# A change to a kernel

A Trainium2 kernel in raw Bass. Each change is traced through the code before it is run; then its result is given, and at the end why.

## The inputs

From the reference program:

~~~python
D_MODEL = 2048
BATCH = 1
SEQ = 256
DEPTH = 1
CTX_LEN = 256
GRID_W = 64
HEAD_DIM = 128
ATT_W = (3 * D_MODEL) // 4
N_Q_HEADS = ATT_W // HEAD_DIM
N_KV_HEADS = 4
Q_PER_KV = N_Q_HEADS // N_KV_HEADS
KV_W = N_KV_HEADS * HEAD_DIM
FNET_W = D_MODEL // 4
N_FNET_GROUPS = 4
FNET_GROUP = FNET_W // N_FNET_GROUPS
ROPE_THETA = 10000.0
ROPE_AXIS_DIM = HEAD_DIM // 2
ROPE_NFREQ = ROPE_AXIS_DIM // 2
Q_BLOCK = 128
EPS = 1e-6
OFF_Q = 0
OFF_K = OFF_Q + ATT_W
OFF_V = OFF_K + KV_W
OFF_ZA = OFF_V + KV_W
OFF_UB = OFF_ZA + ATT_W
OFF_ZB = OFF_UB + FNET_W
OFF_GA = OFF_ZB + FNET_W
OFF_GB = OFF_GA + D_MODEL
IN_W = OFF_GB + D_MODEL
R_ZA = 0
R_UB = OFF_UB - OFF_ZA
R_ZB = OFF_ZB - OFF_ZA
R_GA = OFF_GA - OFF_ZA
R_GB = OFF_GB - OFF_ZA
DEPTH_2 = 2
N_MIXERS = 2
N_SSD_LAYERS = (DEPTH_2 + 1) // 2
N_DSA_LAYERS = DEPTH_2 // 2
DN_ALPHA = (2.0 * DEPTH_2) ** 0.25
DN_BETA = (8.0 * DEPTH_2) ** -0.25
LN_EPS = 1e-5
RMS_EPS = 1e-6
SSD_EXPAND = 2
SSD_D_INNER = SSD_EXPAND * D_MODEL
def setup_inputs(seed=0):
    out = dict(first_inputs(seed))
    for name, value in second_inputs(seed + 1).items():
        if name != "x":
            out[name + "_2"] = value
    return out
def setup_inputs(seed=0):
    import zlib
    import numpy as np
    out = dict(_drawn_inputs(seed))
    spreads = {}
    factors = {'ctx': 3.193,
     'b_ada': 7.295,
     'norm_g': 8.0,
     'q_norm_g': 8.0,
     'k_norm_g': 8.0,
     'final_g': 4.876,
     'ssd_conv_b_2': 5.303,
     'ssd_d_skip_2': 25.742,
     'ssd_norm_g_2': 7.802,
     'dsa_q_norm_g_2': 8.0,
     'dsa_kv_norm_g_2': 8.0}
    for name, (base, spread) in spreads.items():
        noise = np.random.default_rng([zlib.crc32(name.encode()), seed]).standard_normal(out[name].shape)
        drawn = base * np.exp(spread * noise) if base else spread * noise
        out[name] = __import__('jax').numpy.asarray(drawn.astype(out[name].dtype))
    for name, factor in factors.items():
        out[name] = (out[name] * factor).astype(out[name].dtype)
    return out
~~~

## The kernel

This version passes the check below. Parts that the changes do not touch are left out, as marked.

~~~python
from contextlib import ExitStack
import numpy as np
import concourse.bass as bass
from concourse import mybir
F32 = mybir.dt.float32
F32R = mybir.dt.float32r
ALU = mybir.AluOpType
ACT = mybir.ActivationFunctionType
AX_X = mybir.AxisListType.X
ds = bass.ds
P = 128
L = 256
TT = L // P
D = 2048
KD = D // P
CB = 512
EPS = 1e-6
LN_EPS = 1e-5
ROPE_STEPS = 68
HQ, HKV, DH = 12, 4, 128
ATT_SCALE = DH ** -0.5
COL_Q, COL_K, COL_V, COL_ZA, COL_UB, COL_ZB, COL_GA, COL_GB = 0, 1536, 2048, 2560, 4096, 4608, 5120, 7168
# ... lines 23 to 33 left out
T_UNSEEN = T_NEG + 128
T_SEL = T_UNSEEN + 128
# ... lines 36 to 39 left out
T_W = T_DFTC + 256
T_TX = T_ROPE
V_BADA = 0
V_NORM = 48
# ... lines 44 to 49 left out
V_W = 374
RAW = 4
SPLIT = 4
HI2 = 4096
LO = 8192
LO2 = 12288
SPARE = 14336
ZS = LO
# ... lines 58 to 63 stand in the diff
    t[:, T_ID:T_ID + 128] = np.eye(P)
    tri = (i[:, None] <= i[None, :]).astype(np.float32)
    t[:, T_TRI:T_TRI + 384] = np.concatenate([tri, np.ones((P, P)), tri], 1)
    t[:, T_NEG:T_NEG + 128] = np.where(i[None, :] > i[:, None], NEG, 0.0)
    t[:, T_UNSEEN:T_UNSEEN + 128] = np.where(i[None, :] > i[:, None], UNSEEN, 0.0)
    for r in range(4):
        t[r, T_SEL + r % 2] = 1.0
# ... lines 71 to 76 left out
        for tt in range(TT):
# ... lines 78 to 88 left out
        t[:, o + 256:o + 512] = np.sin(th[k * P:(k + 1) * P])
    th = 2 * np.pi * ((i[:, None] * i[None, :]) % P) / P
    ortho = (L * P) ** -0.5
# ... lines 92 to 105 stand in the diff
    blocks("out", 4, 4)
    blocks("ssd_x", 8, 4)
    blocks("ssd_bc", 4, 4)
    blocks("ssd_z", 1, 4)
    blocks("ssd_zo", 7, 8)
    blocks("ssd_out", 4, 1)
    blocks("lat_q", 1, 4)
    blocks("lat_kv", 1, 4, 1, 336)
    blocks("lat_gate0", 2, 4)
    blocks("idx_q", 2, 1)
    blocks("lat_gate", 6, 4)
    for b in range(8):
        tiles.append(("head_q", b, 0, 1, CB))
        tiles.append(("head_kv", b, 0, 4, CB))
    blocks("lat_out", 4, 8)
# ... lines 121 to 138 stand in the diff
        if isinstance(i, int):
            return f(n + step * i)
        return f(n) + i * (f(n + step) - f(n))
    def width(unit):
        return TILES[unit // 2][4]
    BLOCKS = []
    for seg, _, _, _, _ in TILES:
        if seg == "ssd_zo" and all(seg != s for s, _ in BLOCKS):
# ... lines 147 to 153 stand in the diff
                    seg == "in" and b in (1, 5, 6, 7, 8, 9))
                BLOCKS.append((seg, "act" if scalar else "dve"))
    BI = {}
    for n, (seg, _) in enumerate(BLOCKS):
        BI.setdefault(seg, n)
    Z_FREED = sum(1 for seg, who in BLOCKS[:BI["ssd_z"]] if who == "act")
    OUT_FREED = sum(1 for seg, who in BLOCKS[:BI["ssd_z"]] if who == "dve")
# ... lines 161 to 164 left out
    def freed_count(engine, n):
        return sum(1 for _, who in BLOCKS[:n + 1] if who == engine)
    def freed(seg, b=0):
        n = BI[seg]
        if isinstance(b, int):
# ... lines 170 to 177 stand in the diff
        def sem(name):
            return ctx.enter_context(nc.semaphore(name))
        base = (nc.sbuf_base + 31) // 32 * 32
        at = base
        raw = nc.alloc_sbuf_tensor_at("raw", [P, RAW, 4, CB], F32, offset=at)
        at += RAW * 4 * CB * 4
        w_hi = nc.alloc_sbuf_tensor_at("w_hi", [P, SPLIT, 2, CB], F32R, offset=at)
        at += SPLIT * 2 * CB * 4
        w_lo = nc.alloc_sbuf_tensor_at("w_lo", [P, SPLIT, 2, CB], F32R, offset=at)
        at += SPLIT * 2 * CB * 4
        act = nc.alloc_sbuf_tensor_at("act", [P, 2, KD, L], F32R, offset=at)
        actf = nc.alloc_sbuf_tensor_at("actf", [P, 2 * KD * L], F32, offset=at)
        at += 2 * KD * L * 4
        gated = nc.alloc_sbuf_tensor_at("gated", [P, 2, 32, L], F32R, offset=at)
        gatedf = nc.alloc_sbuf_tensor_at("gatedf", [P, 2 * 32 * L], F32, offset=at)
# ... lines 193 to 196 left out
        side = nc.alloc_sbuf_tensor_at("side", [P, 4096], F32, offset=at)
        at += 4096 * 4
        tables = nc.alloc_sbuf_tensor_at("tables", [P, T_W], F32, offset=at)
        at += (T_W * 4 + 31) // 32 * 32
        vec = nc.alloc_sbuf_tensor_at("vec", [P, V_W], F32, offset=at)
# ... lines 202 to 206 left out
        mod = nc.alloc_sbuf_tensor_at("mod", [P, 4, KD], F32, offset=at)
        at += 64 * 4
        sm = nc.alloc_sbuf_tensor_at("sm", [P, 96], F32, offset=at)
        at += 96 * 4
        arena = ctx.enter_context(nc.sbuf_tensor("arena", [P, (at - nc.sbuf_base) // 4], F32))
        ident = tables[:, T_ID:T_ID + 128]
        tx = tables[:, T_TX:T_TX + 1792]
        dtf = gatedf[:, EX:EX + 1792]
        ps = ctx.enter_context(nc.psum_tensor("ps", [P, 8, 512], F32))
        raw_landed = [sem(f"raw_landed{s}") for s in range(RAW)]
# ... lines 217 to 228 stand in the diff
                cols = [COL_K, COL_V, COL_Q, COL_Q + 512, COL_Q + 1024,
                        COL_ZA, COL_ZA + 512, COL_ZA + 1024, COL_ZB, COL_UB]
                return [(0, 4, rows(a["w_in"], k0, cols[b]))]
            if seg in ("gate_a", "gate_b") and j % 3 == 2:
                k0 = 1024 * (seg == "gate_b") + 512 * (j // 3)
                return [(0, 4, rows(a["w_ada"], k0, b * CB + 2 * D))]
            if seg in ("gate_a", "gate_b"):
# ... lines 236 to 270 left out
        def each(engine, turns, body):
            body(0)
            if turns > 1:
                with engine.Fori(1, turns) as i:
                    body(i)
        def last_apart(engine, seg, turns, body):
            after = max(n for n, t in enumerate(TILES) if t[0] == seg) + 1
# ... lines 278 to 297 left out
        S = {n: sem(n) for n in names}
        block = ctx.enter_context(nc.Block())
        @block.sync
# ... lines 301 to 308 stand in the diff
                n0 = FIRST[seg]
                def two(i):
                    for k in range(2):
# ... lines 312 to 319 stand in the diff
            segment("proj", 4, 4)
            segment("out", 4, 4)
            segment("ssd_x", 4, 8)
            segment("ssd_bc", 4, 4)
            for n in range(FIRST["ssd_z"], FIRST["ssd_zo"]):
# ... lines 325 to 331 stand in the diff
                n0 = FIRST["ssd_zo"]
                for j in range(4):
                    load(n0 + j, i, i, 8)
                for t in range(4):
                    out_tile(n0 + 4 + t, i, t, i, 8)
            each(sp, 7, scan_loads)
# ... lines 338 to 349 left out
        def _(e):
            def split(u, i=0, step=0):
                t, h = u // 2, u % 2
                w = width(u)
                if h == 0:
                    e.wait_ge(raw_landed[t % RAW], linear(landed, t, step // 2, i))
                if nth(u) >= SPLIT:
                    e.wait_ge(units_used, linear(lambda v: nth(v) - SPLIT + 1, u, step, i))
                e.activation(w_hi[:, nth(u) % SPLIT, :, :w], raw[:, t % RAW, 2 * h:2 * h + 2, :w],
# ... lines 359 to 365 stand in the diff
            def segment(seg, per, nblocks, epilogue):
                u0 = 2 * FIRST[seg]
                def two(i):
                    for k in range(2):
                        splits(u0 + (k * per * 2) + 4, 2 * per, i, 4 * per)
                        epilogue(2 * i + k, k)
                last_apart(e, seg, nblocks // 2, two)
            def root(out_, in_, ready, value, done):
                e.wait_ge(ready, value)
                e.activation(out_, in_, ACT.Sqrt).then_inc(done, 1)
            vr = side
            n = 0
            def small(dst, src):
                e.dma_start(dst, src).then_inc(S["small_loaded"], 16)
# ... lines 380 to 393 left out
            def rows_in(dst, src):
                e.dma_start(dst, src).then_inc(S["rows_in"], 16)
# ... lines 396 to 399 left out
            rows_in(tables[:, P:T_W], a["tables"][:, P:T_W])
            cols = gated[:, 1, 16:24, :].rearrange("p a b -> p (a b)").rearrange("p (k m) -> p k m", m=P)
            e.wait_ge(S["vec_ready"], 1)
            e.wait_ge(S["c_zero"], 1)
            e.activation(sm[:, 0:32], vec[:, V_C:V_C + 32], ACT.Silu).then_inc(S["silu_c"], 1)
            e.wait_ge(S["silu_c"], 1)
            e.activation(cols[:, :, 0:2], sm[:, 0:32].rearrange("p (j k) -> p k j", j=2),
# ... lines 407 to 443 stand in the diff
                    for tt in range(4 if b == 0 else 2):
                        bank = tt if b == 0 else (0 if b % 2 == 0 else 2) + tt
                        if nrope >= 2:
                            e.wait_ge(S["ss_ready"], nrope - 1)
                        e.activation(side[:, (nrope % 2) * 512:(nrope % 2) * 512 + 512], ps[:, bank, :],
                                     ACT.Square).then_inc(S["sq_ready"], 1)
# ... lines 450 to 453 left out
                elif b == 1:
                    for tt in range(4):
                        e.activation(gatedf[:, LO2 + 2048 + tt * 512:LO2 + 2560 + tt * 512], ps[:, 4 + tt, :],
                                     ACT.Copy).then_inc(act_freed if tt == 3 else S["half_read"], 1)
# ... lines 458 to 461 left out
            for kv in range(HKV):
                e.wait_ge(S["k_turned"], kv + 1)
                e.activation(side[:, kv * 512:(kv + 1) * 512], ps[:, 4 + kv, :], ACT.Copy).then_inc(S["kt_ready"], 1)
# ... lines 465 to 467 left out
            def kv_turn(kv):
# ... lines 469 to 480 left out
                def turn(j):
                    e.wait_ge(S["probs_turned"], 3 * kv + j + 1)
                    e.activation(pt.rearrange("p (b c) -> p b c", b=2), ps[:, 6:8, :], ACT.Copy).then_inc(S["pt_ready"], 1)
                def high(j):
                    e.wait_ge(S["o_gated"], 3 * kv + j + 1)
                    fixed()
                    e.activation(gated[:, 0, ds(3 * kv + j, 1), :],
                                 t0[:, (j % 2) * 256:(j % 2) * 256 + 256].unsqueeze(1), ACT.Copy).then_inc(S["o_hi"], 1)
                e.wait_ge(S["qt_turned"], kv + 1)
                e.activation(qt[:, 0:512], ps[:, 3, :], ACT.Copy).then_inc(S["qt_ready"], 1)
                e.activation(qt[:, 512:768], ps[:, 2, 0:256], ACT.Copy).then_inc(S["qt_ready"], 1)
# ... lines 492 to 506 left out
                e.wait_ge(units_used, ready("in", 6) + 8 * kv)
                for n in range(2):
                    done = act_freed if n == 1 else S["half_read"]
                    if isinstance(kv, int) and kv == 3:
                        e.activation(gatedf[:, HI2 + 3072 + n * 512:HI2 + 3584 + n * 512], ps[:, n, :],
                                     ACT.Copy).then_inc(done, 1)
# ... lines 513 to 609 left out
            def differences(g, lo, n):
# ... lines 611 to 614 left out
                for m in range(lo, lo + n):
# ... lines 616 to 618 left out
                    ins = e.activation(ex[:, o:o + w], rb[:, h * 256 + tt * 128:h * 256 + 256], ACT.Relu,
                                       scale=-1.0, bias=sm[:, 76 + tt * 8 + h:77 + tt * 8 + h])
                    if m % 8 == 7:
                        ins.then_inc(S["diff_ready"], 1)
            def decay(g, n):
                e.wait_ge(S["diff_ready"], 2 * g + n + 1)
                part = ex[:, n * 1536:(n + 1) * 1536]
# ... lines 626 to 636 left out
            def y_scale(g):
                e.wait_ge(S["y_step"], 4 * g + 4)
                for n in range(2):
                    part = tx[:, n * 512:(n + 1) * 512]
                    e.activation(part, part, ACT.Copy, scale=sm[:, 44 + n:45 + n]).then_inc(S["y_ready"], 1)
            def y_high(g, o=0):
                e.wait_ge(S["g_staged"], g + 1)
                for c in range(4):
                    if c % 2 == 0:
                        e.wait_ge(S["y_turned"], 2 * g + 1 + c // 2)
                    e.activation(gated[:, 0, o + c, :], ps[:, 6 + c // 2, (c % 2) * 256:(c % 2) * 256 + 256], ACT.Copy,
                                 scale=sm[:, 72 + c:73 + c]).then_inc(S["y_hi"], 1)
# ... lines 649 to 796 left out
            def heads_turn(t, k, ahead, i, softmax=True, project=True):
# ... lines 798 to 806 left out
                def turn(h):
                    if softmax:
                        e.wait_ge(S["hs_turned"], 4 * (t - 1) + h + 1)
                        e.activation(actf[:, 6912 + (h % 2) * 384:7296 + (h % 2) * 384], ps[:, 6, 0:384],
                                     ACT.Copy).then_inc(S["hs_pt"], 1)
                def high(h):
                    if softmax:
# ... lines 814 to 817 left out
                        e.activation(gated[:, 0, ds(n, 1), :], actf[:, o:o + 256].unsqueeze(1),
                                     ACT.Copy).then_inc(S["ho_hi"], 1)
                def read(part, bank, name):
                    if project:
                        w = actf[:, k * 3072 + part * 1024:k * 3072 + (part + 1) * 1024]
                        e.wait_ge(units_used, nth(2 * FIRST["head_q"]) + 2 + part + 4 * t)
                        e.activation(w.rearrange("p (b c) -> p b c", b=2), ps[:, bank:bank + 2, :],
                                     ACT.Copy, scale=1.0 if part else ATT_SCALE).then_inc(S[name], 1)
# ... lines 826 to 864 left out
        def _(e):
            def split(u, i=0, step=0):
                t, h = u // 2, u % 2
                w, slot = width(u), nth(u) % SPLIT
                e.wait_ge(hi_done, linear(lambda v: nth(v) + 1, u, step, i))
                e.tensor_tensor(w_lo[:, slot, :, :w], raw[:, t % RAW, 2 * h:2 * h + 2, :w],
                                w_hi[:, slot, :, :w].bitcast(F32), ALU.subtract).then_inc(lo_done, 1)
            def gate_sum(u, i, step):
                t, h = u // 2, u % 2
                seg, b, j, _, _ = TILES[t]
                row = 8 * (seg == "gate_b") + 4 * (j // 3) + 2 * h
# ... lines 876 to 882 stand in the diff
                    ins = e.scalar_tensor_tensor(out=acc, in0=raw[:, t % RAW, 2 * h, :], scalar=sm[:, row:row + 1],
                                                 in1=acc, op0=ALU.mult, op1=ALU.add)
                ins.then_inc(S["gate_step"], 1)
                e.wait_ge(S["gate_step"], linear(lambda v: v - nth(v) + 1, u, step, i))
                e.scalar_tensor_tensor(out=acc, in0=raw[:, t % RAW, 2 * h + 1, :], scalar=sm[:, row + 1:row + 2],
                                       in1=acc, op0=ALU.mult, op1=ALU.add).then_inc(lo_done, 1)
            def splits(u0, n, i=0, step=0):
# ... lines 890 to 896 stand in the diff
                def two(i):
                    for k in range(2):
                        splits(u0 + (k * per * 2) + 4, 2 * per, i, 4 * per)
                        epilogue(2 * i + k, k)
                last_apart(e, seg, nblocks // 2, two)
            def mean_root_rstd(n, ss_sem, ss_value, size, mean, root, done, eps=EPS):
                e.wait_ge(ss_sem, ss_value)
                e.tensor_scalar(sm[:, 36:36 + n], sm[:, 32:32 + n], 1.0 / size, eps, ALU.mult, ALU.add).then_inc(mean, 1)
                e.wait_ge(root, 1)
                e.reciprocal(sm[:, 44:44 + n], sm[:, 40:40 + n]).then_inc(done, 1)
            cols = gated[:, 1, 16:24, :].rearrange("p a b -> p (a b)").rearrange("p (k m) -> p k m", m=P)
# ... lines 908 to 910 left out
            e.memset(cols.bitcast(F32), 0.0).then_inc(S["c_zero"], 1)
            e.wait_ge(S["vec_turned"], 1)
            e.tensor_copy(vec[:, :], ps[:, 4, 0:V_W]).then_inc(S["vec_ready"], 1)
            e.wait_ge(S["silu_c"], 1)
            e.wait_ge(S["c_hi"], 1)
# ... lines 916 to 943 stand in the diff
                    o = SPARE + v * 1024 + c * 256
                    t = (HI2 if v else LO) + (4 * q + c) * 256
# ... lines 946 to 959 stand in the diff
                steps += 1
                ins.then_inc(S["rope_step"], 1)
            def settle():
# ... lines 963 to 969 stand in the diff
                        bank = tt if b == 0 else (0 if b % 2 == 0 else 2) + tt
                        src = ps[:, bank, :].rearrange("p (h d) -> p h d", d=DH)
                        if b == 0:
                            dst = gatedf[:, LO2 + tt * 512:LO2 + (tt + 1) * 512]
                        else:
                            dst = gatedf[:, HI2 + tt * 1536 + (b - 2) * 512:HI2 + tt * 1536 + (b - 1) * 512]
                        heads = dst.rearrange("p (h d) -> p h d", d=DH)
# ... lines 977 to 982 left out
                        e.tensor_scalar(sm[:, 48:52], sm[:, 32:36], 1.0 / DH, EPS, ALU.mult, ALU.add).then_inc(S["ss_ready"], 1)
# ... lines 984 to 987 left out
                        if tt == (3 if b == 0 else 1):
                            ins.then_inc(dve_freed, 1)
                            e.wait_ge(dve_freed, freed("in", b))
# ... lines 991 to 1013 left out
            def kv_turn(kv):
# ... lines 1015 to 1025 left out
                def norm(j):
# ... lines 1027 to 1031 left out
                    e.tensor_tensor(v, v, sm[:, 62:64].unsqueeze(2).to_broadcast([P, 2, 512]), ALU.mult).then_inc(S["probs_ready"], 1)
# ... lines 1033 to 1127 left out
            def conv(nb, ch0):
                def go(b, k):
# ... lines 1130 to 1132 left out
                    for s in range(4):
                        for fc in range(4):
                            ch = 4 * b + ch0 + fc
                            o = (fc % 2) * 256
                            src = ps[:, 2 * k + fc // 2, o:o + 256]
# ... lines 1138 to 1256 left out
            def scan_turn(g, i):
                def ahead(m, n=1):
                    splits(ZO + m, n, i, 16)
                def add(t):
# ... lines 1261 to 1353 left out
            for c in range(6):
                bank, o = (4 + c // 2, (c % 2) * 256) if c < 4 else (6, (c - 4) * 256)
                gain = V_QN + c if c < 4 else V_KVN + c - 4
                dst = tx[:, c * 256:(c + 1) * 256] if c < 4 else t0[:, (c - 4) * 256:(c - 3) * 256]
# ... lines 1358 to 1485 left out
            add = residual("lat_out", "half_read")
# ... lines 1487 to 1492 left out
        def _(e):
            def fixed():
                e.wait_ge(S["small_loaded"], 16 * 13)
            def bc(dst, src, done):
                e.dma_start(dst, src.partition_broadcast(P)).then_inc(done, 16)
# ... lines 1498 to 1509 left out
            e.wait_ge(act_freed, freed("in", 1))
# ... lines 1511 to 1515 left out
            e.wait_ge(dve_freed, freed("out", 3))
# ... lines 1517 to 1529 left out
            def stage_scan(g):
# ... lines 1531 to 1542 left out
                e.tensor_copy(sm[:, 72:76], vec[:, ds(4 * g + V_SSDG, 4)]).then_inc(S["g_staged"], 1)
# ... lines 1544 to 1548 left out
            e.wait_ge(units_used, nth(2 * FIRST["lat_out"]))
            bc(side[:, 0:D], a["ln_g_2"][1, :], S["fin_rows"])
            bc(side[:, D:2 * D], a["ln_b_2"][1, :], S["fin_rows"])
# ... lines 1552 to 1554 left out
                e.dma_start(o_v[:, :, q * 512:(q + 1) * 512], x[:, :, q * 512:(q + 1) * 512]).then_inc(S["stored"], 16)
            e.wait_ge(S["stored"], 64)
# ... lines 1557 to 1563 stand in the diff
            def tokens_out(banks, left, kc, slot, c, first, last, w=CB):
                for bank, (hi, lo) in zip(banks, left):
                    e.matmul(ps[:, bank, :w], hi, w_hi[:, slot, c, :w], start=first, stop=False)
                    e.matmul(ps[:, bank, :w], hi, w_lo[:, slot, c, :w], start=False, stop=False)
                    ins = e.matmul(ps[:, bank, :w], lo, w_hi[:, slot, c, :w], start=False, stop=last)
                return ins
            def features_out(bank, hi, lo, slot, c, first, last):
# ... lines 1571 to 1578 left out
            def tok(src, kc, tt):
                return src[:, 0, kc, tt * P:(tt + 1) * P], src[:, 1, kc, tt * P:(tt + 1) * P]
            def gemm(u0, n, src, bank, by_token, i=0, step=0, w=CB, kc0=0, starts=True, ends=True, after=None):
                for m in range(n):
                    def body(c, slot, m=m):
                        kc = kc0 + 2 * m + c
                        if after is not None and kc % 4 == 0:
                            e.wait_ge(after, kc // 4 + 1)
                        first, last = starts and m == 0 and c == 0, ends and m == n - 1 and c == 1
                        if by_token:
                            return tokens_out((bank, bank + 1), (tok(src, kc, 0), tok(src, kc, 1)), kc, slot, c, first, last, w)
                        return features_out(bank, src[:, 0, kc, :], src[:, 1, kc, :], slot, c, first, last)
                    unit(u0 + m, i, step, body)
            def pair_free(n, i=0):
                for sem_, who in ((act_freed, "act"), (dve_freed, "dve")):
                    if n >= 2 and isinstance(i, int) and freed_count(who, n + 2 * i - 2):
                        e.wait_ge(sem_, freed_count(who, n + 2 * i - 2))
            def segment(seg, per, nblocks, body):
                n0 = BI[seg]
                who = BLOCKS[n0][1]
                mine = act_freed if who == "act" else dve_freed
                other, its = (dve_freed, "dve") if who == "act" else (act_freed, "act")
                pair_free(n0)
                def two(i):
                    for k in range(2):
                        done = freed_count(who, n0 - 1) - 1 + k
                        if done >= 0:
                            e.wait_ge(mine, done + 2 * i)
                        if k == 1 and freed_count(its, n0 - 1):
                            e.wait_ge(other, freed_count(its, n0 - 1))
                        body(2 * i + k, k, i, 2 * FIRST[seg] + 2 * per * k, 4 * per)
                each(e, nblocks // 2, two)
            def turn4(src_at, q, b):
                for c in range(4):
                    for tt in range(2):
                        ins = e.transpose(ps[:, b + c // 2, (c % 2) * 256 + tt * P:(c % 2) * 256 + (tt + 1) * P],
                                          src_at(4 * q + c, tt), ident)
                return ins
            e.wait_ge(S["small_loaded"], 16 * 13)
            o = 0
            for n, rows in enumerate((102, 96, 96, 80)):
                ins = e.transpose(ps[:, 4, o:o + rows], t0[0:rows, n * P:(n + 1) * P], ident[0:rows, 0:rows])
# ... lines 1621 to 1676 stand in the diff
                    continue
                if b < 4:
                    e.wait_ge(dve_freed, freed("in", 0))
                else:
                    pair_free(BI["in"] + b)
                gemm(u0, 8, act, 2 * (b % 2), b < 5)
            e.wait_ge(S["rope_step"], ROPE_STEPS)
            e.wait_ge(act_freed, freed("in", 1))
# ... lines 1685 to 1687 left out
                    ins = e.transpose(ps[:, 4 + kv, tt * P:(tt + 1) * P], gatedf[:, o:o + P], ident)
                ins.then_inc(S["k_turned"], 1)
# ... lines 1690 to 1696 stand in the diff
                def product(m):
                    if isinstance(kv, int):
# ... lines 1699 to 1730 left out
                if isinstance(kv, int) and kv == 0:
                    e.wait_ge(act_freed, freed("in", 5))
# ... lines 1733 to 1740 left out
                e.wait_ge(act_freed, freed("in", 5) + kv)
# ... lines 1742 to 1760 left out
            e.wait_ge(act_freed, freed("in", 9))
# ... lines 1762 to 1831 left out
            def x_block(b, k, i, u0, step):
                first = k == 0 and isinstance(i, int)
                after = S["x2_lo"] if first else None
# ... lines 1835 to 1888 left out
            def out_tile(t, g, u0, i, step, high=0, low=YL):
                n = 4 * g + t
                e.wait_ge(dve_freed, out_freed(n - 2))
                bank = 2 * (t % 2)
                for m in range(2):
                    def body(c, slot, m=m):
                        kc = 2 * m + c
                        left = [(gated[:, 0, high + kc, tt * P:(tt + 1) * P],
                                 gated[:, 1, low + kc, tt * P:(tt + 1) * P]) for tt in range(2)]
                        return tokens_out((bank, bank + 1), left, kc, slot, c, kc == 0, kc == 3)
# ... lines 1899 to 1954 left out
            for h in range(16):
# ... lines 1956 to 1959 left out
                bank = 4 + h % 4
# ... lines 1961 to 2069 left out
~~~

## The check

Each version is built for the chip and then run in the instruction-level simulator with its race detector on. The run must end, and the outputs must be finite and agree with the reference within bounds. A version can fail by a data race, a semaphore race, a deadlock, NaN or inf, wrong values, a read of memory that it has not written, or a refusal by the build. The simulator fills memory that was never written with NaN and refuses most reads of bytes that still belong to an earlier tile.

## Change 1, to the kernel above

~~~diff
--- before.py
+++ after.py
@@ -58,6 +58,7 @@
 EX = LO + 2048
 RB = LO + 5120
 YL = 28
+ROWS = 7168
 def make_tables():
     t = np.zeros((P, T_W), np.float32)
     i = np.arange(P)
@@ -92,14 +93,22 @@
     t[:, T_DFTC:T_DFTC + 128] = np.cos(th) * ortho
     t[:, T_DFTC + 128:T_DFTC + 256] = -np.sin(th) * ortho
     return t
+ADA_ORDER = (0, 4, 1, 5, 2, 6, 3, 7)
+ADA_KEYS = ((), (), (), (), (0,), (1,), (), (2, 3))
 def tile_list():
     tiles = []
     def blocks(seg, n, per, dmas=1, width=CB):
         for b in range(n):
             for j in range(per):
                 tiles.append((seg, b, j, dmas, width))
-    blocks("ada", 8, 4)
-    blocks("in", 10, 4)
+    for b, after in zip(ADA_ORDER, ADA_KEYS):
+        for j in range(4):
+            tiles.append(("ada", b, j, 1, CB))
+        for j in after:
+            tiles.append(("key", 0, j, 1, CB))
+    for b in range(1, 10):
+        for j in range(4):
+            tiles.append(("in", b, j, 1, CB))
     blocks("gate_a", 4, 6)
     blocks("gate_b", 4, 6)
     blocks("proj", 4, 4)
@@ -121,18 +130,23 @@
     return tiles
 def by_vector(tile):
     return tile[0] in ("gate_a", "gate_b") and tile[2] % 3 == 2
+def unsplit(tile):
+    return tile[0] == "ada" and tile[2] == 3
 def build(nc, a, out, acs_dram):
     TILES = tile_list()
     NU = 2 * len(TILES)
     FIRST = {}
     for n, t in enumerate(TILES):
         FIRST.setdefault(t[0], n)
-    SPLITS = [0]
+    SPLITS, LOWS = [0], [0]
     for t in TILES:
-        SPLITS += [SPLITS[-1] + (not by_vector(t))] * 1
-        SPLITS += [SPLITS[-1] + (not by_vector(t))] * 1
+        for _ in range(2):
+            SPLITS.append(SPLITS[-1] + (not by_vector(t) and not unsplit(t)))
+            LOWS.append(LOWS[-1] + (not unsplit(t)))
     def nth(u):
         return SPLITS[u]
+    def lows(u):
+        return LOWS[u]
     def landed(tile):
         return 16 * sum(TILES[t][3] for t in range(tile % RAW, tile + 1, RAW))
     def linear(f, n, step, i):
@@ -147,7 +161,7 @@
             for _ in range(7):
                 BLOCKS.append((seg, "act"))
                 BLOCKS.extend([(seg, "dve")] * 4)
-        elif seg not in ("head_q", "head_kv") and all(seg != s for s, _ in BLOCKS):
+        elif seg not in ("head_q", "head_kv", "key") and all(seg != s for s, _ in BLOCKS):
             nb = 1 + max(t[1] for t in TILES if t[0] == seg)
             for b in range(nb):
                 scalar = seg in ("gate_a", "gate_b", "ssd_z", "lat_q", "lat_kv", "lat_gate0", "idx_q", "lat_gate") or (
@@ -170,8 +184,9 @@
             return freed_count(BLOCKS[n + b][1], n + b)
         return freed_count(BLOCKS[n][1], n) + b
     def ready(seg, b=0):
-        per = 2 * sum(t[:2] == (seg, 0) and not by_vector(t) for t in TILES)
-        return nth(2 * FIRST[seg]) + per + per * b
+        b0 = TILES[FIRST[seg]][1]
+        per = 2 * sum(t[:2] == (seg, b0) and not by_vector(t) for t in TILES)
+        return nth(2 * FIRST[seg]) + per + per * (b - b0)
     with ExitStack() as ctx:
         def sb(name, shape, dt=F32):
             return ctx.enter_context(nc.sbuf_tensor(name, shape, dt))
@@ -217,12 +232,15 @@
         hi_done = sem("hi_done")
         lo_done = sem("lo_done")
         units_used = sem("units_used")
+        unsplit_used = sem("unsplit_used")
         act_freed = sem("act_freed")
         dve_freed = sem("dve_freed")
         def tile_source(seg, b, j):
             def rows(w, k0, c0, n=CB, chunks=4):
                 return w[k0:k0 + chunks * P, :].rearrange("(c p) n -> p c n", p=P)[:, :, ds(c0, n)]
             k0 = j * 512
+            if seg == "key":
+                return [(0, 4, rows(a["w_in"], k0, COL_K))]
             if seg == "ada":
                 return [(0, 4, rows(a["w_ada"], k0, b * CB))]
             if seg == "in":
@@ -301,8 +319,10 @@
         def _(sp):
             def load(n, b, i=0, step=0):
                 seg, _, j, _, w = TILES[n]
-                if n >= RAW or not isinstance(i, int):
-                    sp.wait_ge(lo_done, 2 * (n - RAW) + 2 + 2 * step * i)
+                if n >= RAW and unsplit(TILES[n - RAW]):
+                    sp.wait_ge(unsplit_used, sum(unsplit(t) for t in TILES[:n - RAW + 1]))
+                elif n >= RAW or not isinstance(i, int):
+                    sp.wait_ge(lo_done, lows(2 * (n - RAW) + 2) + 2 * step * i)
                 for c0, c, src in tile_source(seg, b, j):
                     sp.dma_start(raw[:, n % RAW, c0:c0 + c, :w], src).then_inc(raw_landed[n % RAW], 16)
             def segment(seg, per, nblocks):
@@ -312,8 +332,7 @@
                         for j in range(per):
                             load(n0 + k * per + j, 2 * i + k, i, 2 * per)
                 each(sp, nblocks // 2, two)
-            segment("ada", 4, 8)
-            for n in range(FIRST["in"], FIRST["gate_a"]):
+            for n in range(FIRST["gate_a"]):
                 load(n, TILES[n][1])
             segment("gate_a", 6, 4)
             segment("gate_b", 6, 4)
@@ -325,7 +344,7 @@
                 load(n, 0)
             def out_tile(n, g, t, i, step):
                 w = a["ssd_w_out_2"].rearrange("(g c p) n -> p g c n", p=P, c=4)
-                sp.wait_ge(lo_done, 2 * (n - RAW) + 2 + 2 * step * i)
+                sp.wait_ge(lo_done, lows(2 * (n - RAW) + 2) + 2 * step * i)
                 sp.dma_start(raw[:, n % RAW:n % RAW + 1, :, :],
                              w[:, ds(g, 1), :, t * CB:(t + 1) * CB]).then_inc(raw_landed[n % RAW], 16)
             def scan_loads(i):
@@ -359,7 +378,7 @@
                              ACT.Copy).then_inc(hi_done, 1)
             def splits(u0, n, i=0, step=0):
                 for u in range(u0, u0 + n):
-                    if u < NU and not by_vector(TILES[u // 2]):
+                    if u < NU and not by_vector(TILES[u // 2]) and not unsplit(TILES[u // 2]):
                         split(u, i, step)
             def fixed():
                 e.wait_ge(S["small_loaded"], 16 * 13)
@@ -407,37 +426,79 @@
                          ACT.Copy).then_inc(S["c_hi"], 1)
             splits(0, 4)
             e.wait_ge(S["rows_in"], 16 * 5)
-            for n in range(4):
-                splits(4 + 4 * n, 4)
-                src = x[:, n, :] if n < 2 else side[:, (n - 2) * D:(n - 1) * D]
-                e.activation(gatedf[:, n * D:(n + 1) * D], src, ACT.Square,
+            def rows_of(n):
+                return x[:, n, :] if n < 2 else side[:, (n - 2) * D:(n - 1) * D]
+            def square(n):
+                e.activation(gatedf[:, n * D:(n + 1) * D], rows_of(n), ACT.Square,
                              accum_out=sm[:, 32 + n:33 + n]).then_inc(S["squares1"], 1)
-            root(sm[:, 40:44], sm[:, 36:40], S["mean1"], 1, S["root1"])
-            splits(20, 2)
-            e.wait_ge(S["rstd1"], 1)
-            e.wait_ge(S["squares1"], 4)
-            for n in range(4):
-                src = x[:, n, :] if n < 2 else side[:, (n - 2) * D:(n - 1) * D]
-                dst = gatedf[:, n * D:(n + 1) * D] if n < 2 else src
-                e.activation(dst, src, ACT.Copy, scale=sm[:, 44 + n:45 + n]).then_inc(S["xn_ready"], 1)
-                splits(22 + 4 * n, 4 if n < 3 else 2)
-            for n in range(8):
-                splits(36 + 4 * n, 4)
+            def normalise(n):
+                e.activation(gatedf[:, n * D:(n + 1) * D] if n < 2 else rows_of(n), rows_of(n), ACT.Copy,
+                             scale=sm[:, 44 + n:45 + n]).then_inc(S["xn_ready"], 1)
+            def h_copy(n):
                 o = (LO if n < 4 else HI2) + (n % 4) * 1024
-                b = 4 + 2 * (n % 2)
+                b = 2 * (n % 2)
                 e.wait_ge(S["h_turned"], n + 1)
                 e.activation(gatedf[:, o:o + 1024].rearrange("p (b c) -> p b c", b=2), ps[:, b:b + 2, :],
                              ACT.Copy).then_inc(S["h_copied"], 1)
-            for n in range(8):
+            def h_high(n):
                 r, q = (gated if n % 2 else act), n // 2
                 o = SPARE + (n % 2) * 1024
                 e.wait_ge(S["h_affine"], 4 * n + 4)
                 e.activation(r[:, 0, 4 * q:4 * q + 4, :], gatedf[:, o:o + 1024].rearrange("p (c t) -> p c t", c=4),
                              ACT.Copy).then_inc(S["h_hi"], 1)
-            u0 = 2 * FIRST["in"]
+            splits(4, 2)
+            square(0)
+            splits(6, 4)
+            square(1)
+            splits(10, 2)
+            square(2)
+            splits(12, 2)
+            square(3)
+            splits(14, 4)
+            root(sm[:, 40:44], sm[:, 36:40], S["mean1"], 1, S["root1"])
+            splits(18, 2)
+            e.wait_ge(S["rstd1"], 1)
+            e.wait_ge(S["squares1"], 4)
+            normalise(0)
+            splits(20, 2)
+            normalise(1)
+            splits(22, 4)
+            normalise(2)
+            splits(26, 2)
+            normalise(3)
+            splits(28, 2)
+            h_copy(0)
+            for n in range(3):
+                splits(32 + n, 1)
+                h_copy(1 + n)
+            splits(35, 2)
+            h_copy(4)
+            splits(37, 1)
+            h_copy(5)
+            splits(40, 1)
+            h_copy(6)
+            splits(41, 1)
+            h_copy(7)
+            splits(42, 1)
+            h_high(0)
+            splits(43, 1)
+            h_high(1)
+            splits(44, 3)
+            h_high(2)
+            splits(47, 1)
+            h_high(3)
+            splits(48, 13)
+            h_high(4)
+            splits(61, 1)
+            h_high(5)
+            splits(62, 10)
+            h_high(6)
+            h_high(7)
+            splits(72, 2)
+            u0 = 2 * FIRST["in"] - 8
             nrope = 0
             for b in range(6):
-                early = 2 if b in (3, 4, 5) else 0
+                early = (6, 0, 0, 2, 2, 2)[b]
                 splits(u0 + 8 * b + 4 + early, 8 - early)
                 e.wait_ge(units_used, ready("in", b))
                 if b in (0, 2, 3, 4):
@@ -876,7 +937,7 @@
                 acc = side[:, ds(D + 512 * (b + 2 * i), 512)]
                 if h == 0:
                     e.wait_ge(raw_landed[t % RAW], linear(landed, t, step // 2, i))
-                e.wait_ge(lo_done, linear(lambda v: v, u, step, i))
+                e.wait_ge(lo_done, linear(lows, u, step, i))
                 if row == 0:
                     ins = e.tensor_scalar(acc, raw[:, t % RAW, 2 * h, :], sm[:, 0:1], None, ALU.mult)
                 else:
@@ -890,7 +951,7 @@
                 for u in range(u0, u0 + n):
                     if u < NU and by_vector(TILES[u // 2]):
                         gate_sum(u, i, step)
-                    elif u < NU:
+                    elif u < NU and not unsplit(TILES[u // 2]):
                         split(u, i, step)
             def segment(seg, per, nblocks, epilogue):
                 u0 = 2 * FIRST[seg]
@@ -916,28 +977,27 @@
             e.tensor_tensor(cols[:, :, 2:4], sm[:, 0:32].rearrange("p (j k) -> p k j", j=2),
                             cols[:, :, 0:2].bitcast(F32), ALU.subtract).then_inc(S["c_ready"], 1)
             splits(0, 4)
-            def ada_rows(b):
-                e.wait_ge(units_used, ready("ada", b))
-                e.tensor_scalar(actf[0:4, 512 * b:512 * b + 512], ps[0:4, 2 * (b % 2), :], 1.0, None,
+            def ada_rows(p):
+                e.wait_ge(unsplit_used, p + 1)
+                o = ROWS + 512 * (p % 2)
+                e.tensor_scalar(actf[0:4, o:o + 512], ps[0:4, 4 + p % 2, :], 1.0, None,
                                 ALU.mult).then_inc(dve_freed, 1)
-            for b in range(8):
-                splits(8 * b + 4, 8)
-                if b == 1:
-                    mean_root_rstd(4, S["squares1"], 4, D, S["mean1"], S["root1"], S["rstd1"])
-                ada_rows(b)
-            e.wait_ge(S["mod_turned"], 1)
-            for v in range(2):
-                sh = ps[:, 1, v:32:2]
-                sc = ps[:, 1, 32 + v:64:2]
-                e.tensor_tensor(mod[:, 2 * v + 1, :], sh, vec[:, V_BADA:V_BADA + 16], ALU.add).then_inc(S["mod_step"], 1)
-                e.tensor_tensor(mod[:, 2 * v, :], sc, vec[:, V_BADA + 16:V_BADA + 32], ALU.add).then_inc(S["mod_step"], 1)
-                e.wait_ge(S["mod_step"], 2 * v + 2)
-                e.scalar_tensor_tensor(out=mod[:, 2 * v, :], in0=mod[:, 2 * v, :], scalar=1.0,
-                                       in1=vec[:, V_NORM:V_NORM + 16], op0=ALU.add, op1=ALU.mult).then_inc(S["mod_ready"], 1)
-            e.wait_ge(S["mod_ready"], 2)
-            e.wait_ge(S["h_copied"], 8)
+            def modulate(q):
+                e.wait_ge(S["mod_turned"], q + 1)
+                part = mod[:, :, 4 * q:4 * q + 4]
+                def turned(o):
+                    return ps[:, 7, o + 8 * q:o + 8 * q + 8].rearrange("p (c v) -> p v c", v=2)
+                def vector(o):
+                    return vec[:, o + 4 * q:o + 4 * q + 4].unsqueeze(1).to_broadcast([P, 2, 4])
+                e.tensor_tensor(part[:, 1:4:2, :], turned(0), vector(V_BADA), ALU.add).then_inc(S["mod_step"], 1)
+                e.tensor_tensor(part[:, 0:4:2, :], turned(32), vector(V_BADA + 16), ALU.add).then_inc(S["mod_step"], 1)
+                e.wait_ge(S["mod_step"], 2 * q + 2)
+                e.scalar_tensor_tensor(out=part[:, 0:4:2, :], in0=part[:, 0:4:2, :], scalar=1.0,
+                                       in1=vector(V_NORM), op0=ALU.add, op1=ALU.mult).then_inc(S["mod_ready"], 1)
             def affine(n):
                 v, q = n % 2, n // 2
+                e.wait_ge(S["mod_ready"], q + 1)
+                e.wait_ge(S["h_copied"], 8)
                 if n >= 2:
                     e.wait_ge(S["h_lo"], n - 1)
                 for c in range(4):
@@ -946,14 +1006,58 @@
                     e.tensor_scalar(gatedf[:, o:o + 256], gatedf[:, t:t + 256],
                                     mod[:, 2 * v, 4 * q + c:4 * q + c + 1], mod[:, 2 * v + 1, 4 * q + c:4 * q + c + 1],
                                     ALU.mult, ALU.add).then_inc(S["h_affine"], 1)
-            affine(0)
-            for n in range(8):
-                if n < 7:
-                    affine(n + 1)
+            def h_low(n):
                 e.wait_ge(S["h_hi"], n + 1)
                 o = SPARE + (n % 2) * 1024
                 low(gatedf[:, o:o + 1024], gated if n % 2 else act, 4 * (n // 2), 4).then_inc(S["h_lo"], 1)
-            u0 = 2 * FIRST["in"]
+            splits(4, 8)
+            ada_rows(0)
+            splits(12, 6)
+            mean_root_rstd(4, S["squares1"], 4, D, S["mean1"], S["root1"], S["rstd1"])
+            splits(18, 2)
+            ada_rows(1)
+            splits(20, 4)
+            splits(24, 2)
+            modulate(0)
+            splits(26, 2)
+            ada_rows(2)
+            splits(28, 8)
+            ada_rows(3)
+            splits(36, 5)
+            modulate(1)
+            splits(41, 1)
+            affine(0)
+            affine(1)
+            splits(42, 2)
+            h_low(0)
+            h_low(1)
+            ada_rows(4)
+            splits(44, 2)
+            affine(2)
+            affine(3)
+            splits(46, 2)
+            h_low(2)
+            h_low(3)
+            splits(48, 6)
+            ada_rows(5)
+            splits(54, 4)
+            modulate(2)
+            affine(4)
+            affine(5)
+            splits(58, 4)
+            h_low(4)
+            h_low(5)
+            splits(62, 2)
+            ada_rows(6)
+            splits(64, 8)
+            ada_rows(7)
+            modulate(3)
+            affine(6)
+            affine(7)
+            h_low(6)
+            h_low(7)
+            splits(72, 2)
+            u0 = 2 * FIRST["in"] - 8
             steps = 0
             def step(ins):
                 nonlocal steps
@@ -963,7 +1067,7 @@
                 e.wait_ge(S["rope_step"], steps)
             nrope = 0
             for b in range(6):
-                early = 2 if b in (3, 4, 5) else 0
+                early = (6, 0, 0, 2, 2, 2)[b]
                 splits(u0 + 8 * b + 4 + early, 8 - early)
                 if b in (0, 2, 3, 4):
                     for tt in range(4 if b == 0 else 2):
@@ -1557,7 +1661,7 @@
         @block.tensor
         def _(e):
             def unit(u, i, step, body):
-                e.wait_ge(lo_done, linear(lambda v: v + 1, u, step, i))
+                e.wait_ge(lo_done, linear(lambda v: lows(v) + 1, u, step, i))
                 for c in range(2):
                     last = body(c, nth(u) % SPLIT)
                 last.then_inc(units_used, 1)
@@ -1621,56 +1725,110 @@
                 o += rows
             ins.then_inc(S["vec_turned"], 1)
             cols = gated[:, 1, 16:24, :].rearrange("p a b -> p (a b)").rearrange("p (k m) -> p k m", m=P)
-            def modulation(b, k, i, u0, step, bank=0, m0=0, n=8):
+            def modulation(p, m0, n):
                 for m in range(m0, m0 + n):
                     def body(c, slot, m=m):
                         kc = 2 * m + c
-                        e.matmul(ps[:, bank + 2 * k, :], cols[:, kc, :], w_hi[:, slot, c, :], start=kc == 0, stop=False)
-                        return e.matmul(ps[:, bank + 2 * k, :], cols[:, kc, :], w_lo[:, slot, c, :], start=False, stop=kc == 15)
-                    unit(u0 + m - m0, i, step, body)
+                        e.matmul(ps[:, 4 + p % 2, :], cols[:, kc, :], w_hi[:, slot, c, :], start=kc == 0, stop=False)
+                        return e.matmul(ps[:, 4 + p % 2, :], cols[:, kc, :], w_lo[:, slot, c, :], start=False, stop=False)
+                    unit(2 * ADA[p] + m, 0, 0, body)
+            def modulation_rest(p):
+                t = ADA[p] + 3
+                e.wait_ge(raw_landed[t % RAW], landed(t))
+                for c in range(4):
+                    ins = e.matmul(ps[:, 4 + p % 2, :], cols[:, 12 + c, :].bitcast(F32), raw[:, t % RAW, c, :],
+                                   start=False, stop=c == 3)
+                ins.then_inc(unsplit_used, 1)
+            def turn_rows(p):
+                e.wait_ge(dve_freed, p + 1)
+                for c in range(4):
+                    o = ROWS + 512 * (p % 2) + c * P
+                    w = 8 * ADA_ORDER[p] + 2 * c
+                    ins = e.matmul(ps[:, 7, w:w + 2], actf[0:4, o:o + P],
+                                   tables[0:4, T_SEL:T_SEL + 2], start=True, stop=True)
+                if p % 2 == 1:
+                    ins.then_inc(S["mod_turned"], 1)
+            def turn_xn(n):
+                src = gatedf if n < 4 else side
+                e.wait_ge(S["xn_ready"], 2 if n < 4 else 4)
+                e.wait_ge(S["rows_in"], 16 * 5)
+                if n >= 2:
+                    e.wait_ge(S["h_copied"], n - 1)
+                turn4(lambda c, tt: src[:, tt * D + c * P:tt * D + (c + 1) * P], n % 4,
+                      2 * (n % 2)).then_inc(S["h_turned"], 1)
+            def keys(j, between=None):
+                e.wait_ge(S["h_lo"], 2 * j + 2)
+                for m in range(2):
+                    def body(c, slot, m=m):
+                        kc = 4 * j + 2 * m + c
+                        ins = tokens_out([0, 1, 2, 3],
+                                         [tok(act, kc, 0), tok(act, kc, 1), tok(gated, kc, 0), tok(gated, kc, 1)],
+                                         kc, slot, c, kc == 0, kc == 15)
+                        if between and m == 0 and c == 0:
+                            between()
+                        return ins
+                    unit(2 * KEY[j] + m, 0, 0, body)
             e.wait_ge(S["c_ready"], 1)
-            ADA = BI["ada"]
-            assert ADA == 0
-            def first_two(i):
-                for k in range(2):
-                    if k == 1:
-                        e.wait_ge(dve_freed, 2 * i)
-                    modulation(2 * i + k, k, i, 8 * k, 16)
-                    if k == 1:
-                        e.wait_ge(dve_freed, 2 * i + 1)
-            each(e, 2, first_two)
-            def turn_rows(b0, b1):
-                e.wait_ge(dve_freed, freed("ada", b1 - 1))
-                for c in range(4 * b0, 4 * b1):
-                    ins = e.matmul(ps[:, 1, 2 * c:2 * c + 2], actf[0:4, c * P:(c + 1) * P],
-                                   tables[0:4, T_SEL:T_SEL + 2], start=True, stop=True)
-                return ins
-            for b in range(4, 8):
-                e.wait_ge(dve_freed, b - 1)
-                for half in range(2):
-                    modulation(b, b % 2, 0, 8 * b + 4 * half, 0, m0=4 * half, n=4)
-                    n = 2 * (b - 4) + half
-                    src = gatedf if n < 4 else side
-                    if n == 0:
-                        e.wait_ge(S["xn_ready"], 4)
-                        e.wait_ge(S["rows_in"], 16 * 5)
-                    if n >= 2:
-                        e.wait_ge(S["h_copied"], n - 1)
-                    turn4(lambda c, tt: src[:, tt * D + c * P:tt * D + (c + 1) * P], n % 4,
-                          4 + 2 * (n % 2)).then_inc(S["h_turned"], 1)
-                turn_rows(0 if b == 4 else b - 1, b)
-            e.wait_ge(S["h_copied"], 8)
-            turn_rows(7, 8).then_inc(S["mod_turned"], 1)
-            e.wait_ge(S["mod_ready"], 2)
-            for b in range(6):
-                u0 = 2 * FIRST["in"] + 8 * b
-                if b < 2:
+            ADA = [n for n, t in enumerate(TILES) if t[0] == "ada" and t[2] == 0]
+            KEY = [n for n, t in enumerate(TILES) if t[0] == "key"]
+            assert BI["ada"] == 0 and ADA[4] == 16 and KEY[0] == 20
+            modulation(0, 0, 6)
+            modulation_rest(0)
+            modulation(1, 0, 2)
+            turn_rows(0)
+            modulation(1, 2, 4)
+            modulation_rest(1)
+            e.wait_ge(dve_freed, 1)
+            modulation(2, 0, 2)
+            turn_rows(1)
+            modulation(2, 2, 4)
+            modulation_rest(2)
+            e.wait_ge(dve_freed, 2)
+            modulation(3, 0, 2)
+            turn_rows(2)
+            turn_xn(0)
+            for n in range(3):
+                modulation(3, 2 + n, 1)
+                turn_xn(1 + n)
+            modulation(3, 5, 1)
+            modulation_rest(3)
+            e.wait_ge(dve_freed, 3)
+            modulation(4, 0, 1)
+            turn_xn(4)
+            modulation(4, 1, 1)
+            turn_rows(3)
+            turn_xn(5)
+            for n in range(2):
+                modulation(4, 2 + n, 1)
+                turn_xn(6 + n)
+            modulation(4, 4, 2)
+            modulation_rest(4)
+            keys(0)
+            e.wait_ge(dve_freed, 4)
+            modulation(5, 0, 2)
+            turn_rows(4)
+            modulation(5, 2, 4)
+            modulation_rest(5)
+            keys(1)
+            e.wait_ge(dve_freed, 5)
+            modulation(6, 0, 2)
+            turn_rows(5)
+            modulation(6, 2, 4)
+            modulation_rest(6)
+            e.wait_ge(dve_freed, 6)
+            modulation(7, 0, 2)
+            turn_rows(6)
+            modulation(7, 2, 4)
+            modulation_rest(7)
+            keys(2, lambda: turn_rows(7))
+            keys(3)
+            for b in range(1, 6):
+                u0 = 2 * FIRST["in"] - 8 + 8 * b
+                if b == 1:
                     for m in range(8):
-                        if b == 0 and m % 2 == 0:
-                            e.wait_ge(S["h_lo"], m + 2)
-                        def body(c, slot, m=m, b=b):
+                        def body(c, slot, m=m):
                             kc = 2 * m + c
-                            return tokens_out([4 * b + t for t in range(4)],
+                            return tokens_out([4, 5, 6, 7],
                                               [tok(act, kc, 0), tok(act, kc, 1), tok(gated, kc, 0), tok(gated, kc, 1)],
                                               kc, slot, c, kc == 0, kc == 15)
                         unit(u0 + m, 0, 0, body)
@@ -1690,7 +1848,7 @@
             probs = gatedf[:, LO2:LO2 + 1024]
             pt = gatedf[:, LO2 + 1024:LO2 + 2048]
             qt = side[:, 3328:4096]
-            u0 = 2 * FIRST["in"] + 48
+            u0 = 2 * FIRST["in"] + 40
             pair_free(BI["in"] + 6)
             def kv_turn(kv):
                 token = isinstance(kv, int) and kv == 3
~~~

### Trace

1. Hunks in order.
- `ROWS = 7168` adds an offset in `actf`.
- `tile_list` interleaves ada and new `key` tiles, and `in` now runs from 1.
- `unsplit` (ada j==3) leaves `SPLITS`, so it leaves `nth`. New `LOWS`/`lows`.
- `BLOCKS` skips `key`, and `ready` is rebased by `b0`.
- New semaphore `unsplit_used` and a `key` source.
- SP: `load` and `out_tile` wait through `lows` or `unsplit_used`.
- ACT: splits skip unsplit tiles, with a new schedule of squares, normalise, `h_copy` (banks 0-3) and `h_high`.
- DVE: the `lo_done` wait of `gate_sum` uses `lows`, and `splits` skips unsplit. `ada_rows` reads banks 4/5, `modulate` reads bank 7, and there are `affine` and `h_low`.
- PE: `unit` uses `lows`. `modulation` on banks 4/5, `modulation_rest` on raw, `turn_rows` to bank 7, `turn_xn` and `keys` on banks 0-3. `in` b=1 goes to banks 4-7.
- The last base becomes `+ 40`.

2. Tile numbering. Orders p=0..3 take tiles 0-15, p=4 takes 16-19, key 0 is 20, p=5 is 21-24, key 1 is 25, p=6 is 26-29, p=7 is 30-33, and keys 2 and 3 are 34 and 35. `in` starts at 36, so `2 * FIRST["in"] - 8` is 64. For b=1 that gives 72, the first in unit. `early` = 6 for b=0 gives splits(74, 2), which continues `splits(72, 2)`. The numbering holds. `ready("in", 0)` gives `nth(72)`, all key units used, as intended.

3. Does `modulation_rest` use legal operands and the right rows? Tile j=3 loads k0=1536, so chunks 12..15, matching `cols[:, 12 + c, :]`. Both sides are F32 and the output is one 512-column bank. Its start is False after kc 0..11 in the same bank, and it waits on `raw_landed`. The raw slot is reloaded only after `unsplit_used`: tile 7 waits for tile 3 with value 1, and tile 23 waits for tile 19 with value 5. The slot is protected.

4. Banks 4/5: `modulation(2)` follows `wait_ge(dve_freed, 1)`, p=3 waits 2, p=4 waits 3, and p=7 waits 6. Each is p-1, which is exactly the evacuation of p-2. Bank 4 held the vec transpose earlier; DVE copied it before `c_ready`, on which PE waits.

5. Bank 7: can `turn_rows(2)` write while `modulate(0)` reads? `turn_rows(2)` waits `dve_freed` 3, incremented by `ada_rows(2)`, which DVE issues after `modulate(0)`. VectorE is a strict FIFO queue by the Trainium skill's TensorE page. `modulate(0)` also ends with an operation that waits for its two PSUM readers through `mod_step`. Likewise `turn_rows(4)` waits 5 after `modulate(1)`, and `turn_rows(6)` waits 7 after `modulate(2)`. For b=1, bank 7 comes after `keys(3)`, which waits `h_lo` 8, behind `modulate(3)`.

6. Columns: p=1 is block 4, so w = 32 + 2c. `turned(32)` for q=0 reads 32..39 as (c v), and p=0 fills 0..7. The selector gives v. `mod_step` reaches 2q+2 at each wait. Values agree. Whether unseen lines wait on `mod_ready` beyond these cannot be told.

7. `ROWS` bytes: `actf` 7168..8191 is `act[:, 1, 12:16]`, next written by `h_low(6)`. DVE gets there only after `modulate(3)` waits `mod_turned` 4, which the last matmul of `turn_rows(7)` posts. Slot reuse: `ada_rows(2)` waits `unsplit_used` 3, behind `turn_rows(0)` on PE. Matmuls complete in program order per the skill's TensorE page, so this is ordered.

8. Staging: `h_low(1)` writes `gatedf` 8192..9215, the LO source that `affine(0)` has already read. `affine(2)` waits `h_lo` 1. `cols` at 12288..14335 is untouched by copies ending at 12287. Banks 0-3: `keys(0)` waits `h_lo` 2, reached only after `affine` waited `h_copied` 8. No clash.

9. Progress near the keys: unit 43 has nth 33, so ACT needs `units_used` 30. That is every split unit through `modulation(4)`, before `keys(0)`. DVE then reaches `h_low(1)` and `keys(0)` proceeds. Unit 44 (nth 34) needs 31, the first key unit. This front part flows.

10. Who else uses `nth` as a difference? `gate_sum` still holds, outside any hunk (the hunks end at line 882 and resume at 890):
`ins.then_inc(S["gate_step"], 1)`
`e.wait_ge(S["gate_step"], linear(lambda v: v - nth(v) + 1, u, step, i))`
Before the change, v - nth(v) counted the by_vector units before v, so the first trip waited 1. Now `nth` also omits unsplit units: eight ada tiles, 16 units. Tiles 0-35 and in 36-71 precede gate_a at tile 72. Its first by_vector tile is j=2, tile 74, u=148. nth(148) = 148 - 16 = 132, so the wait is 148 - 132 + 1 = 17.

11. Can `gate_step` be 17 there? Each `gate_sum` posts one increment, by its first instruction. At u=148 the value is 1. The old wait of 1 would only be a meaningful guard if nothing else posts it; no printed line does. The next increment comes from the next `gate_sum` on the same DVE queue, behind the wait, so the wait cannot be met. A middle gate (k-th by_vector unit) would want k+17 against k+1, always 16 short. The change turned the `lo_done` wait above into `lows` but not this one.

12. Consequence: DVE stops before the second `scalar_tensor_tensor`, `lo_done` stays at lows(148), PE `unit` for tile 75 waits lows+1, SP's reload of slot 74 % 4 waits too, and ACT runs out of `units_used`. Nothing releases DVE.

13. Weighing: the front rearrangement traced clean for bank, raw and `actf` reuse. The unchanged `v - nth(v) + 1` is a certain stall on every schedule, at the first gate tile. The forecast is a deadlock.

Verdict before the run: it deadlocks (chance of passing: 3 in 100).

### Result

The version deadlocked.

~~~text
DeadlockException: Deadlock detected!
simulate(): machine quiescent with 47 timeline(s) still parked — deadlock:
  core 0 I-1552: parked on SemWait { wait: SyncWait { sync_type: semaphore, id: 102, ant_name: Some("raw_landed2"), wait_mode: sem_ge_imm, wait_value: Some(320), wait_reg: None }, receive_overhead_ns: 4 }
  core 0 I-221: parked on SemWait { wait: SyncWait { sync_type: semaphore, id: 105, ant_name: Some("lo_done"), wait_mode: sem_ge_imm, wait_value: Some(134), wait_reg: None }, receive_overhead_ns: 0 }
  core 0 I-4356: parked on SemWait { wait: SyncWait { sync_type: semaphore, id: 145, ant_name: Some("gate_step"), wait_mode: sem_ge_imm, wait_value: Some(17), wait_reg: None }, receive_overhead_ns: 7 }
  core 0 I-7252: parked on SemWait { wait: SyncWait { sync_type: semaphore, id: 163, ant_name: Some("proj_lo"), wait_mode: sem_ge_imm, wait_value: Some(4), wait_reg: None }, receive_overhead_ns: 8 }
[cut]
~~~

## Trying a fix

Steps 10 to 12 found this fault: the 17 on `gate_step` is 148 - 132 + 1 at u=148. `lo_done` 134 is SP's reload behind tile 74, lows(150), and `raw_landed2` 320 is tile 78's landing. The message is cut; `proj_lo` 4 likely waits downstream.

~~~diff
--- before.py
+++ after.py
@@ -945,5 +945,5 @@
                                                  in1=acc, op0=ALU.mult, op1=ALU.add)
                 ins.then_inc(S["gate_step"], 1)
-                e.wait_ge(S["gate_step"], linear(lambda v: v - nth(v) + 1, u, step, i))
+                e.wait_ge(S["gate_step"], linear(lambda v: lows(v) - nth(v) + 1, u, step, i))
                 e.scalar_tensor_tensor(out=acc, in0=raw[:, t % RAW, 2 * h + 1, :], scalar=sm[:, row + 1:row + 2],
                                        in1=acc, op0=ALU.mult, op1=ALU.add).then_inc(lo_done, 1)
~~~

Both `lows` and `nth` omit unsplit units, so their difference counts only the by_vector units before v: 132 - 132 + 1 = 1 at u=148, and one more for each later gate unit. The loop step stays linear. No other printed line subtracts `nth` from a raw unit number. The run already passed the rearranged front without a reported race. The remaining risk is a left-out line that still counts by the old numbers, or a wrong value seen only at the end. Chance of passing: 88 in 100.

The patched version passed the check.

The run confirms that with `lows(v) - nth(v) + 1` the version ends with agreeing outputs and no reported race; the patched version was not run on a chip. The patch cures the fault and gives up no overlap and no part of the change. The cause's "`proj_lo` 4 likely waits downstream" is a guess at left-out lines. No other printed line needs the same mend.

## Why change 1 failed

The rule comes from the code: `gate_sum` must wait for a count of its own increments, so unit v may count only the `by_vector` units before it. In the passing kernel `nth` skipped only those units, so `v - nth(v)` was that count and the first wait was 1. A chip would likely hang too, since no printed line gives another way to reach the larger count (not run).

The trace in hindsight. The forecast before the first run was right. Steps 10 and 11 decided it. Step 12 is false in "ACT runs out of `units_used`". Its last splits before tile 78 are those of tiles 75 and 76; the largest need is `nth(153)` - 3 = 132, and `units_used` has 132. ACT stops on `raw_landed2`, waiting for tile 78. The pass of the patched version supports steps 3 to 9 in the simulator only. Step 6 left `mod_ready` waits in unseen lines open; that pass shows none that stalls there.

To carry over. When a change makes a counting function skip a new class of items, recompute every expression that subtracts it from a raw index, including lines outside the diff, at the first trip.
